# A change to a kernel

A Trainium2 kernel in Tile. Each change is traced through the code before it is run; then its result is given, and at the end why.

## The reference

~~~python
import jax, jax.numpy as jnp
from jax import lax
import numpy as np
D_MODEL = 1024
BATCH = 1
SEQ = 1024
DEPTH = 2
N_MIXERS = 2
N_ATTN_LAYERS = (DEPTH + 1) // 2
N_POOL_LAYERS = DEPTH // 2
GRID_W = 64
EPS = 1e-6
HEAD_DIM = 64
N_HEADS = D_MODEL // HEAD_DIM
N_KV_HEADS = 4
GQA_GROUP = N_HEADS // N_KV_HEADS
Q_BLOCK = 128
ROPE_THETA = 10000.0
ROPE_PAIRS = HEAD_DIM // 4
QKV_DIM = (N_HEADS + 2 * N_KV_HEADS) * HEAD_DIM
POOL_WINDOWS = (2, 4, 8, 16)
N_POOL_GROUPS = len(POOL_WINDOWS)
POOL_GROUP_W = D_MODEL // N_POOL_GROUPS
MEM_LEN = 256
X_HEADS = 4
X_HEAD_DIM = D_MODEL // X_HEADS
D_FF = 2816
CONV_W = 3
kernel_name = "hybrid_axial_gqa_pool_encoder"
def rmsnorm(x, gain):
    x32 = x.astype(jnp.float32)
    y = x32 * lax.rsqrt(jnp.mean(x32 * x32, axis=-1, keepdims=True) + EPS)
    return (y * gain.astype(jnp.float32)).astype(x.dtype)
def axial_rope_tables(seq_len):
    n_rows = seq_len // GRID_W
    row = jnp.repeat(jnp.arange(n_rows, dtype=jnp.float32), GRID_W)
    col = jnp.tile(jnp.arange(GRID_W, dtype=jnp.float32), n_rows)
    inv_freq = ROPE_THETA ** (-jnp.arange(ROPE_PAIRS, dtype=jnp.float32) / ROPE_PAIRS)
    ang = jnp.stack([row[:, None] * inv_freq, col[:, None] * inv_freq], axis=1)
    return jnp.cos(ang), jnp.sin(ang)
def apply_axial_rope(x, cos, sin):
    b, s, h, d = x.shape
    xs = x.astype(jnp.float32).reshape(b, s, h, 2, 2, ROPE_PAIRS)
    x1, x2 = xs[..., 0, :], xs[..., 1, :]
    c = cos[None, :, None]
    sn = sin[None, :, None]
    out = jnp.stack([x1 * c - x2 * sn, x2 * c + x1 * sn], axis=-2)
    return out.reshape(b, s, h, d).astype(x.dtype)
def axial_gqa_attention(h, w_qkv, q_gain, k_gain, w_o):
    b, s, _ = h.shape
    qkv = h @ w_qkv
    q_end = N_HEADS * HEAD_DIM
    k_end = q_end + N_KV_HEADS * HEAD_DIM
    q = qkv[..., :q_end].reshape(b, s, N_HEADS, HEAD_DIM)
    k = qkv[..., q_end:k_end].reshape(b, s, N_KV_HEADS, HEAD_DIM)
    v = qkv[..., k_end:].reshape(b, s, N_KV_HEADS, HEAD_DIM)
    q = rmsnorm(q, q_gain)
    k = rmsnorm(k, k_gain)
    cos, sin = axial_rope_tables(s)
    q = apply_axial_rope(q, cos, sin) * (HEAD_DIM ** -0.5)
    k = apply_axial_rope(k, cos, sin)
    n_blk = s // Q_BLOCK
    qb = q.reshape(b, n_blk, Q_BLOCK, N_KV_HEADS, GQA_GROUP, HEAD_DIM).transpose(1, 0, 3, 4, 2, 5)
    kt = k.transpose(0, 2, 1, 3)
    vt = v.transpose(0, 2, 1, 3)
    def attend_block(q_blk):
        scores = jnp.einsum('bkgqd,bksd->bkgqs', q_blk, kt).astype(jnp.float32)
        p = jax.nn.softmax(scores, axis=-1).astype(vt.dtype)
        return jnp.einsum('bkgqs,bksd->bkgqd', p, vt)
    o = lax.map(attend_block, qb)
    o = o.transpose(1, 0, 4, 2, 3, 5).reshape(b, s, N_HEADS * HEAD_DIM)
    return o @ w_o
def multiscale_pool_mixer(h, w_grp, scale):
    b, s, d = h.shape
    hg = h.astype(jnp.float32).reshape(b, s, N_POOL_GROUPS, POOL_GROUP_W)
    csum = jnp.concatenate(
        [jnp.zeros((b, 1, N_POOL_GROUPS, POOL_GROUP_W), jnp.float32), jnp.cumsum(hg, axis=1)], axis=1)
    t = jnp.arange(s)[:, None]
    win = jnp.array(POOL_WINDOWS, dtype=jnp.int32)[None, :]
    lo = jnp.clip(t - win // 2, 0, s)
    hi = jnp.clip(t + win - win // 2, 0, s)
    s_hi = jnp.take_along_axis(csum, hi[None, :, :, None], axis=1)
    s_lo = jnp.take_along_axis(csum, lo[None, :, :, None], axis=1)
    count = (hi - lo).astype(jnp.float32)[None, :, :, None]
    mixed = (s_hi - s_lo) / count - hg
    y = jnp.einsum('bsgc,gcd->bsgd', mixed, w_grp.astype(jnp.float32)).reshape(b, s, d)
    return (y * scale.astype(jnp.float32)).astype(h.dtype)
def memory_cross_attention(h, mem_n, w_q, w_kv, w_o):
    b, s, _ = h.shape
    m = mem_n.shape[1]
    q = (h @ w_q).reshape(b, s, X_HEADS, X_HEAD_DIM) * (X_HEAD_DIM ** -0.5)
    kv = mem_n @ w_kv
    k = kv[..., :D_MODEL].reshape(b, m, X_HEADS, X_HEAD_DIM)
    v = kv[..., D_MODEL:].reshape(b, m, X_HEADS, X_HEAD_DIM)
    scores = jnp.einsum('bshd,bmhd->bhsm', q, k).astype(jnp.float32)
    p = jax.nn.softmax(scores, axis=-1).astype(v.dtype)
    o = jnp.einsum('bhsm,bmhd->bshd', p, v).reshape(b, s, D_MODEL)
    return o @ w_o
def conv_gated_ffn(h, w_up, conv_w, conv_b, w_down):
    u = h @ w_up
    up = jnp.pad(u, ((0, 0), (1, 1), (0, 0)))
    u = up[:, :-2] * conv_w[0] + up[:, 1:-1] * conv_w[1] + up[:, 2:] * conv_w[2] + conv_b
    gate, val = u[..., :D_FF], u[..., D_FF:]
    return (jax.nn.silu(gate) * val) @ w_down
def setup_inputs(seed: int = 0) -> dict:
    key = jax.random.key(seed)
    ks = jax.random.split(key, 24)
    f32 = jnp.float32
    def nrm(k, shape, scale):
        return jax.random.normal(k, shape, f32) * scale
    def gain(k, shape):
        return 1.0 + 0.05 * jax.random.normal(k, shape, f32)
    na, nb = N_ATTN_LAYERS, N_POOL_LAYERS
    return {
        "x": nrm(ks[0], (BATCH, SEQ, D_MODEL), 1.0),
        "mem": nrm(ks[1], (BATCH, MEM_LEN, D_MODEL), 1.0),
        "attn_norm": gain(ks[2], (na, D_MODEL)),
        "attn_w_qkv": nrm(ks[3], (na, D_MODEL, QKV_DIM), D_MODEL ** -0.5),
        "attn_q_gain": gain(ks[4], (na, HEAD_DIM)),
        "attn_k_gain": gain(ks[5], (na, HEAD_DIM)),
        "attn_w_o": nrm(ks[6], (na, N_HEADS * HEAD_DIM, D_MODEL), (N_HEADS * HEAD_DIM) ** -0.5),
        "pool_norm": gain(ks[7], (nb, D_MODEL)),
        "pool_w": nrm(ks[8], (nb, N_POOL_GROUPS, POOL_GROUP_W, POOL_GROUP_W), POOL_GROUP_W ** -0.5),
        "pool_scale": gain(ks[9], (nb, D_MODEL)),
        "xattn_norm": gain(ks[10], (DEPTH, D_MODEL)),
        "mem_norm": gain(ks[11], (DEPTH, D_MODEL)),
        "xattn_w_q": nrm(ks[12], (DEPTH, D_MODEL, D_MODEL), D_MODEL ** -0.5),
        "xattn_w_kv": nrm(ks[13], (DEPTH, D_MODEL, 2 * D_MODEL), D_MODEL ** -0.5),
        "xattn_w_o": nrm(ks[14], (DEPTH, D_MODEL, D_MODEL), D_MODEL ** -0.5),
        "ffn_norm": gain(ks[15], (DEPTH, D_MODEL)),
        "ffn_w_up": nrm(ks[16], (DEPTH, D_MODEL, 2 * D_FF), D_MODEL ** -0.5),
        "ffn_conv_w": nrm(ks[17], (DEPTH, CONV_W, 2 * D_FF), CONV_W ** -0.5),
        "ffn_conv_b": nrm(ks[18], (DEPTH, 2 * D_FF), 0.02),
        "ffn_w_down": nrm(ks[19], (DEPTH, D_FF, D_MODEL), D_FF ** -0.5),
        "final_norm": gain(ks[20], (D_MODEL,)),
    }
def reference(x, mem, attn_norm, attn_w_qkv, attn_q_gain, attn_k_gain, attn_w_o,
              pool_norm, pool_w, pool_scale,
              xattn_norm, mem_norm, xattn_w_q, xattn_w_kv, xattn_w_o,
              ffn_norm, ffn_w_up, ffn_conv_w, ffn_conv_b, ffn_w_down,
              final_norm):
    ia = 0
    ib = 0
    for i in range(DEPTH):
        if i % N_MIXERS == 0:
            x = x + axial_gqa_attention(rmsnorm(x, attn_norm[ia]), attn_w_qkv[ia],
                                        attn_q_gain[ia], attn_k_gain[ia], attn_w_o[ia])
            ia += 1
        else:
            x = x + multiscale_pool_mixer(rmsnorm(x, pool_norm[ib]), pool_w[ib], pool_scale[ib])
            ib += 1
        x = x + memory_cross_attention(rmsnorm(x, xattn_norm[i]), rmsnorm(mem, mem_norm[i]),
                                       xattn_w_q[i], xattn_w_kv[i], xattn_w_o[i])
        x = x + conv_gated_ffn(rmsnorm(x, ffn_norm[i]), ffn_w_up[i], ffn_conv_w[i],
                               ffn_conv_b[i], ffn_w_down[i])
    return rmsnorm(x, final_norm)
_drawn_inputs = setup_inputs
def setup_inputs(seed=0):
    import zlib
    import numpy as np
    out = dict(_drawn_inputs(seed))
    spreads = {}
    factors = {'attn_norm': 8.0,
     'attn_q_gain': 8.0,
     'attn_k_gain': 8.0,
     'xattn_norm': 7.677,
     'mem_norm': 5.33,
     'ffn_conv_b': 9.59,
     'pool_norm': 3.791,
     'pool_scale': 3.934,
     'ffn_norm': 3.691}
    for name, (base, spread) in spreads.items():
        noise = np.random.default_rng([zlib.crc32(name.encode()), seed]).standard_normal(out[name].shape)
        drawn = base * np.exp(spread * noise) if base else spread * noise
        out[name] = __import__('jax').numpy.asarray(drawn.astype(out[name].dtype))
    for name, factor in factors.items():
        out[name] = (out[name] * factor).astype(out[name].dtype)
    return out
~~~

## The kernel

This version passes the check below. Parts that the changes do not touch are left out, as marked.

~~~python
from contextlib import ExitStack
from functools import partial
import numpy as np
import concourse.bass as bass
import concourse.tile as tile
from concourse import mybir
from concourse.masks import make_identity
F32 = mybir.dt.float32
F32R = mybir.dt.float32r
AF = mybir.ActivationFunctionType
OP = mybir.AluOpType
AX = mybir.AxisListType
P = 128
D = 1024
S = 1024
NT = S // P
# ... lines 17 to 21 left out
NKV = 4
# ... lines 23 to 26 left out
XH = 4
XHD = D // XH
FF = 2816
NF = FF // P
PAD = 8
PIECE = P - 2 * PAD
NPIECE = -(-S // PIECE)
LAST = S - (NPIECE - 1) * PIECE
POOL_ORDER = ((0, "rest"), (2, "stage"), (3, "split"), (5, "norm"), (1, "fetch"), (10, "go"), (6, "split2"),
              (4, "stage2"), (12, "go2"), (4, "out"), (1, "scale"), (2, "mix"), (5, "turn"))
TA, E0, ES, EN = 0, 3, 2, 3
N_SLOTS = 20
def rope_tables():
    rows = S // GRID_W
# ... lines 41 to 45 left out
    cos = np.stack([c, c], axis=2).reshape(S, HD)
    sin = np.stack([-s, s], axis=2).reshape(S, HD)
    return np.ascontiguousarray(np.concatenate([cos, sin], axis=1).astype(np.float32))
def band_table():
    t = np.arange(S)
    parts = []
    for w in WINDOWS:
        lo, hi = np.clip(t - w // 2, 0, S), np.clip(t + w - w // 2, 0, S)
        inside = (t[:, None] >= lo[None, :]) & (t[:, None] < hi[None, :])
        b = inside / (hi - lo)[None, :].astype(np.float64) - np.eye(S)
        first, last = np.zeros((P, PIECE)), np.zeros((P, LAST))
        first[PAD:] = b[:P - PAD, :PIECE]
        last[:LAST + PAD] = b[S - LAST - PAD:, S - LAST:]
        parts += [b[PIECE - PAD:2 * PIECE + PAD, PIECE:2 * PIECE], first, last]
    return np.ascontiguousarray(np.concatenate(parts, axis=1).astype(np.float32))
def skewed(n, *stages):
    for step in range(n + max(lag for lag, _ in stages)):
# ... lines 63 to 65 left out
class Slots:
# ... lines 67 to 72 left out
    def get(self):
        i = min(self.whole(), key=lambda i: max(self.freed[i, 0], self.freed[i, 1]))
        del self.freed[i, 0], self.freed[i, 1]
# ... lines 76 to 78 left out
    def get_half(self):
        h = min(self.freed, key=lambda h: (self.freed[h], (h[0], 1 - h[1]) in self.freed))
        del self.freed[h]
# ... lines 82 to 90 left out
class Seven:
    LO, HI = slice(0, 512), slice(512, 1024)
    def __init__(self, kn, w, columns, X, Xd, gain):
        self.kn, self.nc, self.R = kn, kn.nc, kn.R
        self.w, self.columns, self.X, self.Xd, self.gain = w, columns, X, Xd, gain
        self.H, self.raws, self.ops, self.bank, self.spare, self.ps, self.r = {}, {}, {}, {}, [], {}, {}
    def rows(self, t):
        self.nc.sync.dma_start(out=self.Xd[t * P:(t + 1) * P, :], in_=self.X[t])
        self.r[t] = self.kn.row_rstd(self.X[t])
    def norm(self, t):
        x = self.X[t]
        self.nc.vector.scalar_tensor_tensor(x, x, self.r.pop(t), self.gain, op0=OP.mult, op1=OP.mult)
    def turn(self, t):
        self.ps[t] = [self.kn.psB() for _ in range(2)]
        for b in range(NK):
            self.nc.tensor.transpose(self.ps[t][b // 4][:, b % 4 * P:(b % 4 + 1) * P],
                                     self.X[t][:, b * P:(b + 1) * P], self.kn.ident)
    def parts(self, name, t):
        if name not in self.H:
            self.H[name] = [self.R.get(), self.R.get()]
        return (self.R.v(s, 4)[:, :, t // 2 * P:(t // 2 + 1) * P] for s in self.H[name])
    def keep(self, name, t, src):
        self.kn.hi_lo(*self.parts(name, t), src.rearrange("p (a b) -> p a b", a=4))
    def late(self, name, t):
        lo, hi = self.LO, self.HI
        src = {"T2": self.X[t][:, hi], "T3": self.X[t][:, lo], "T4": self.X[t - 1][:, hi]}[name]
        self.keep(name, t, src)
    def sub(self, e, out, p, q):
        e.tensor_tensor(out=out, in0=p, in1=q, op=OP.subtract)
    def take1(self, t):
        nc, ps, lo, hi = self.nc, self.ps[t], self.LO, self.HI
        x, y = self.X[t - t % 2], self.X[t]
        nc.scalar.copy(y[:, lo], ps[0])
        if t % 2:
            self.sub(nc.vector, x[:, lo], ps[0], x[:, lo])
            self.sub(nc.vector, y[:, hi], ps[1], x[:, lo])
            self.sub(nc.vector, y[:, lo], ps[1], y[:, lo])
    def take2(self, t):
        nc, ps, lo, hi = self.nc, self.ps.pop(t), self.LO, self.HI
        x, y = self.X[t - t % 2], self.X[t]
        if t % 2 == 0:
            nc.scalar.copy(y[:, hi], ps[1])
            self.keep("B11", t, ps[0])
            self.keep("B21", t, ps[1])
        else:
            self.keep("T1", t, x[:, lo])
            self.keep("B22", t, ps[1])
            if t < 4:
                self.fourth(nc.gpsimd, t)
    def fourth(self, e, t):
        x, y, hi = self.X[t - 1], self.X[t], self.HI
        self.sub(e, x[:, hi], x[:, hi], y[:, hi])
    def load(self, f, js=(0, 1)):
        tiles = self.raws.setdefault(f, [])
        more = len(js) if js == (0,) else 4 - len(tiles)
        tiles.extend(self.spare.pop(0) if self.spare else self.kn.scr() for _ in range(more))
        for j in js:
            c = self.columns(f)[j]
            src = self.w[:, c:c + P].rearrange("(k p) n -> p k n", p=P)
            self.nc.sync.dma_start(out=tiles[j].rearrange("p (k n) -> p k n", k=NK), in_=src)
# ... lines 151 to 163 stand in the diff
        for name in names:
            h = self.ops[f, name] = self.R.get_half()
            self.kn.hi_lo(*self.halves(h), self.blocks(f)[name])
    def product(self, f, left, right, out, start):
        R = self.R
        ah, al = (x.rearrange("p (k n) -> p k n", k=4) for x in self.halves(self.ops[f, left]))
        bh, bl = (R.v(s, 4) for s in self.H[right])
        for k in range(4):
            self.kn.mm3(out, ah[:, k], al[:, k], bh[:, k], bl[:, k], start and k == 0, k == 3, not start)
        R.put_half(self.ops.pop((f, left)))
    @staticmethod
    def half(u, h):
        return u.rearrange("p (t h c) -> p h t c", h=2, c=P)[:, h]
    def put(self, u, h, p):
        self.nc.scalar.copy(self.half(u, h), p.rearrange("p (t c) -> p t c", c=P))
    def add(self, u, h, p):
        u = self.half(u, h)
        self.nc.vector.tensor_tensor(out=u, in0=p.rearrange("p (t c) -> p t c", c=P), in1=u, op=OP.add)
    def p2(self, f):
        x = self.kn.psA()[:, :512]
        self.product(f, "A12", "B21", x, True)
        u = self.bank[f] = {"g": self.kn.scr()}
        return lambda: self.put(u["g"], 0, x)
    def p1(self, f):
        u = self.bank[f]
        z = u["z"] = self.kn.psB()
        self.product(f, "A11", "B11", z, True)
        return lambda: self.add(u["g"], 0, z)
    def p5(self, f):
        u = self.bank[f]
        y = u["y"] = self.kn.psB()
        self.product(f, "S1", "T1", y, True)
        u["v"] = self.kn.scr()
        return lambda: self.put(u["v"], 1, y)
    def p6(self, f):
        u = self.bank[f]
        self.product(f, "S2", "T2", u["z"], False)
        return lambda: self.put(u["g"], 1, u["z"])
    def p3(self, f):
        u = self.bank[f]
        self.product(f, "S4", "B22", u["y"], False)
        return lambda: self.add(u["g"], 1, u["y"])
    def p7(self, f):
        u = self.bank[f]
        self.product(f, "S3", "T3", u["z"], False)
        return lambda: self.add(u["v"], 1, u["z"])
    def p4(self, f):
# ... lines 211 to 222 stand in the diff
            gemm(n, t)
            free(n, t)
            u = turns.get(i)
            if u is not None:
                self.turn(u)
            extras.get(i, lambda: None)()
            add(n, t)
            if n:
                self.rows(t)
            if u is not None:
                self.take1(u)
            if n:
                self.norm(t)
            if u is not None:
                self.take2(u)
        dve = self.nc.vector
        read = {2: self.p2(0), 1: self.p1(0)}
        self.turn(t)
        read[2]()
        self.take1(t)
        self.take2(t)
        split(0, "S1")
        read[2], read[0], read[5] = self.p2(1), self.p1(1), self.p5(0)
        read[2]()
        late("T2", t)
        split(0, "S2")
        read[1]()
        late("T2", 5)
        read[6] = self.p6(0)
        split(0, "S4")
        read[0]()
        late("T3", 1)
        late("T3", 3)
        read[5]()
# ... lines 257 to 296 stand in the diff
    def __init__(self, ctx, tc, a, out):
        self.ctx, self.tc, self.nc, self.a, self.out = ctx, tc, tc.nc, a, out
        pool = lambda name, **k: ctx.enter_context(tc.tile_pool(name=name, bufs=1, **k))
        self.cst = pool("cst")
        self.rp = pool("rslots")
        self.fp = pool("fp")
        self.st = pool("st")
        self.R = Slots([self.rp.tile([P, 2048], F32R, name=f"R{i}") for i in range(N_SLOTS)])
        nc = self.nc
        self.ident = self.cst.tile([P, P], F32, name="ident")
        make_identity(nc, self.ident)
        self.mh = self.cst.tile([P, 8], F32, name="mh")
        nc.vector.memset(self.mh, -0.5)
    def psA(self):
        return self.ps.tile([P, 1024], F32, name="pA", bufs=self.banks[0])
    def psB(self):
        return self.ps.tile([P, 512], F32, name="pB", bufs=self.banks[1])
    def psum(self, name, *banks):
        self.banks = banks
        self.ps = self.tc.tile_pool(name=name, bufs=1, space=bass.MemoryType.PSUM, reuse_waits="tile")
        return self.ps
    def scr(self):
        return self.fp.tile([P, 1024], F32, name="scr", bufs=6)
    def stat(self, n, name):
        return self.st.tile([P, n], F32, name=name, bufs=4)
    def hi_lo(self, hi, lo, src, scale=None):
        nc = self.nc
        if scale is None:
            nc.scalar.activation(hi, src, AF.Copy)
            nc.vector.tensor_tensor(out=lo, in0=src, in1=hi.bitcast(F32), op=OP.subtract)
        else:
            nc.scalar.activation(hi, src, AF.Copy, scale=scale)
            nc.vector.scalar_tensor_tensor(lo, src, scale, hi.bitcast(F32), op0=OP.mult, op1=OP.subtract)
    def load_w(self, hi, lo, src, a):
        rv = self.scr().rearrange("p (a b) -> p a b", a=a)
        self.nc.sync.dma_start(out=rv, in_=src)
        self.hi_lo(hi, lo, rv)
    def load_piece(self, w, c0, slots):
        src = w[:, c0:c0 + 256].rearrange("(k p) n -> p k n", p=P)
        h, l = (self.R_(s).rearrange("p (a b) -> p a b", a=8) for s in slots)
        for g in range(2):
            self.load_w(h[:, 4 * g:4 * g + 4], l[:, 4 * g:4 * g + 4], src[:, 4 * g:4 * g + 4, :], 4)
    def stage_piece(self, w, c0, slots, gs=(0, 1)):
        src = w[:, c0:c0 + 256].rearrange("(k p) n -> p k n", p=P)
        h, l = (self.R_(s).rearrange("p (a b) -> p a b", a=8) for s in slots)
        parts = []
        for g in gs:
            raw = self.scr().rearrange("p (a b) -> p a b", a=4)
            self.nc.sync.dma_start(out=raw, in_=src[:, 4 * g:4 * g + 4, :])
            parts.append(lambda raw=raw, g=g: self.hi_lo(h[:, 4 * g:4 * g + 4], l[:, 4 * g:4 * g + 4], raw))
        return parts
    def R_(self, s):
        return self.R.tiles[s] if isinstance(s, int) else s
    def load_rows(self, w, n):
        slots = [self.R.get() for _ in range(4)]
        src = w[:, n * 512:(n + 1) * 512].rearrange("(k p) n -> p k n", p=P)
        for g in range(2):
            h, l = (self.R.v(s, 4) for s in slots[2 * g:2 * g + 2])
            for k in range(2):
# ... lines 356 to 358 left out
    def bcast(self, row):
        t = self.scr()
# ... lines 361 to 363 left out
    def rstd(self, ss, n, width):
# ... lines 365 to 367 left out
        nc.gpsimd.tensor_scalar(ms, ss, 1.0 / width, EPS, op0=OP.mult, op1=OP.add)
        r = self.stat(n, "rs")[:m]
        nc.gpsimd.tensor_tensor(out=r, in0=ms, in1=self.mh[:m, :n], op=OP.pow)
        return r
    def row_rstd(self, x, junk=None):
        ss = self.stat(1, "ss")[:x.shape[0]]
        junk = self.psA() if junk is None else junk
        self.nc.scalar.activation(junk, x, AF.Square, accum_out=ss)
        return self.rstd(ss, 1, D)
    def normed(self, x, gain, dst):
        r = self.row_rstd(x, None if x is dst else dst)
        self.nc.vector.scalar_tensor_tensor(dst, x, r, gain, op0=OP.mult, op1=OP.mult)
# ... lines 380 to 399 left out
    def project(self, w, lhs, X, norm, free, ahead):
        ws = None
        go = []
        for n in range(2):
            ws = self.load_rows(w, n)
            def gemm(t):
# ... lines 406 to 409 left out
                self.nc.vector.tensor_tensor(out=x, in0=p, in1=x, op=OP.add)
                if n:
                    norm[0](t)
                    free(t)
                    if t == NT - 3:
                        go.append(ahead())
# ... lines 416 to 419 left out
            skewed(NT, (0, gemm), *([(1, turn)] if n else []))
            self.R.put(*ws)
    def norm_into(self, X, gain):
        hT, hs = [], {}
        def first(t):
            hs[t] = self.scr()
            self.normed(X[t], gain, hs[t])
        def second(t):
            if t % 4 == 0:
                hT.append([self.R.get() for _ in range(4)])
            self.transposed(hs.pop(t), self.put_T(hT[t // 4], t))
        return (first, second), hT
    def attention(self):
# ... lines 433 to 435 left out
        K = [[R.get() for _ in range(2)] for _ in range(2)]
        V = [R.get() for _ in range(2)]
        units = [(j, hh, i) for j in range(NT // 2) for hh in range(NH) for i in range(2)]
        Q, prs, OT, sums = {}, {}, [], {}
        def scores(u):
# ... lines 441 to 453 left out
            nc.vector.tensor_reduce(nm, s, axis=AX.X, op=OP.max, negate=True)
            pr = prs[u] = self.scr()
            rs = self.stat(1, "sum")
            nc.scalar.activation(pr, s, AF.Exp, bias=nm, accum_out=rs)
            ri = self.stat(1, "inv")
            nc.vector.reciprocal(ri, rs)
            nc.gpsimd.tensor_scalar(pr, pr, ri, 1.0, op0=OP.mult, op1=OP.mult)
# ... lines 461 to 463 left out
        with tc.tile_pool(name="qk", bufs=1, reuse_waits="tile") as qk, self.psum("psq", 1, 6) as self.ps:
# ... lines 465 to 468 left out
            def tables():
# ... lines 470 to 476 left out
                nc.gpsimd.tensor_scalar(gq, gq, HD ** -0.5, 1.0, op0=OP.mult, op1=OP.mult)
                tk = self.scr().rearrange("p (t i c) -> p t i c", t=NT, i=2)
                for dst, g in ((tk, gk), (tab, gq)):
                    nc.gpsimd.tensor_tensor(out=dst[:, :, 0], in0=tab[:, :, 0],
                                            in1=g[:, None, :].to_broadcast([P, NT, HD]), op=OP.mult)
                    d6, t6 = (x[:, :, 1].rearrange("p t (x i c) -> p t x i c", x=2, i=2) for x in (dst, tab))
                    g4 = g.rearrange("p (x i c) -> p x i c", x=2, i=2)
                    for x in range(2):
                        for i in range(2):
                            nc.gpsimd.tensor_tensor(out=d6[:, :, x, i], in0=t6[:, :, x, i],
                                                    in1=g4[:, None, x, 1 - i].to_broadcast([P, NT, ROPE_PAIRS]),
                                                    op=OP.mult)
                tabs["k"], tabs["q"] = tk, tab
            hT = [[R.get() for _ in range(4)] for _ in range(2)]
# ... lines 491 to 497 left out
            def head_rstd(p):
# ... lines 499 to 501 left out
                nc.vector.tensor_reduce(ss, sq.rearrange("p (h c) -> p h c", h=4), axis=AX.X, op=OP.add)
                return self.rstd(ss, 4, HD)
            def roped(p, r, tab, t):
                qn = qk.tile([P, 256], F32, name="qn", bufs=2)
                q3 = qn.rearrange("p (h c) -> p h c", h=4)
                nc.vector.tensor_tensor(out=q3, in0=p.rearrange("p (h c) -> p h c", h=4),
                                        in1=r[:, :, None].to_broadcast([P, 4, HD]), op=OP.mult)
# ... lines 509 to 512 left out
                for i in range(2):
                    nc.vector.tensor_tensor(out=b5[:, :, :, i, :], in0=q5[:, :, :, 1 - i, :],
                                            in1=s5[:, None, :, i, :].to_broadcast([P, 4, 2, ROPE_PAIRS]), op=OP.mult)
                nc.vector.tensor_tensor(out=q3, in0=q3, in1=tab[:, t, 0][:, None, :].to_broadcast([P, 4, HD]), op=OP.mult)
                nc.gpsimd.tensor_tensor(out=qn, in0=qn, in1=b, op=OP.add)
                return q3
            def split_k(kr, half):
                kst = R.hv(half)[:, :768].rearrange("p (h i c) -> p h i c", h=4, i=3)
                nc.scalar.activation(kst[:, :, 0:3:2], kr[:, :, None, :].to_broadcast([P, 4, 2, HD]), AF.Copy)
                nc.vector.tensor_tensor(out=kst[:, :, 1], in0=kr, in1=kst[:, :, 0].bitcast(F32), op=OP.subtract)
# ... lines 523 to 541 left out
            order = [(half, g) for half in range(2) for g in range(NKV)]
            items = [None] * NT + [(half, g, t) for half, g in order for t in range(4 * half, 4 * half + 4)]
            hs, ps, rs, turned = {}, {}, {}, {}
            kst = [R.get_half() for _ in range(2)]
            def load(i):
                hs[i] = self.scr()
                nc.sync.dma_start(out=hs[i], in_=xin[i * P:(i + 1) * P, :])
# ... lines 549 to 551 left out
            def turn_h(i):
                if i < NT:
                    self.transposed(hs.pop(i), self.put_T(hT[i // 4], i))
            def gemm(i):
# ... lines 556 to 570 left out
                if t % 4 == 3:
                    if ws is w0:
# ... lines 573 to 575 left out
            def rope(i):
                t = i if i < NT else items[i][2]
                turned[i] = roped(ps.pop(i)[:, :256], rs.pop(i), tabs["k" if i < NT else "q"], t)
            def split(i):
                turned[i] = split_k(turned[i], kst[i % 2]) if i < NT else split_q(turned[i])
            def turn(i):
                if i < NT:
                    turn_k(turned.pop(i), i)
                    if i == NT - 1:
                        R.put_half(*kst)
                else:
                    half, g, t = items[i]
                    turn_q(turned.pop(i), t, Q[g, half])
            def piece(n):
                sets[order[n]] = w0 if n == 0 else wk if n % 2 else wv
                return self.stage_piece(w, order[n][1] * 256, sets[order[n]])
            def step(i):
                for lag, stage in ((3, split), (2, rope)):
# ... lines 594 to 596 left out
                if 0 <= n < len(order):
                    if i % 4 == 3:
                        parts.append(piece(n))
                    elif i % 4 != 0:
                        parts[n][i % 4 - 1]()
                if 0 <= i < NT - 3:
                    load(i + 3)
# ... lines 604 to 606 left out
                if 0 <= i < len(items):
                    gemm(i)
# ... lines 609 to 613 left out
            with tc.manual_schedule():
                load(0)
# ... lines 616 to 619 left out
                load(1)
# ... lines 621 to 626 left out
                load(2)
# ... lines 628 to 633 left out
        with tc.tile_pool(name="at", bufs=1, reuse_waits="tile") as at:
# ... lines 635 to 637 left out
            def turn_p(u):
                ph, pl = parts(u)
                c = slice(u % 2 * P, (u % 2 + 1) * P)
                self.transposed(prs.pop(u), lambda g, p: self.hi_lo(ph[:, 4 * g:4 * g + 4, c], pl[:, 4 * g:4 * g + 4, c], p))
            def values(u):
# ... lines 643 to 654 left out
                if hh % 2 == 0:
                    sums[0] = at.tile([P, 256], F32, name="osum", bufs=2)
                oo = sums[0][(hh % 2) * HD:(hh % 2 + 1) * HD]
                nc.scalar.copy(oo, o[HD:])
                nc.vector.tensor_tensor(out=oo, in0=o[:HD], in1=oo, op=OP.add)
                if hh % 2:
                    hi, lo = (R.v(x, 8)[:, hh // 2] for x in OT[j])
                    nc.gpsimd.tensor_scalar(hi, sums[0], 1.0, 1.0, op0=OP.mult, op1=OP.mult)
                    nc.gpsimd.tensor_tensor(out=lo, in0=sums[0], in1=hi.bitcast(F32), op=OP.subtract)
# ... lines 664 to 669 left out
    def memory_T(self, i):
# ... lines 671 to 673 left out
        for t in range(MEM // P):
            h = self.scr()
# ... lines 676 to 725 left out
    def cross(self, i, hT, qT, ws):
# ... lines 727 to 744 left out
        def scores(t):
# ... lines 746 to 754 left out
            nc.vector.tensor_reduce(nm, s, axis=AX.X, op=OP.max, negate=True)
            pr = prs[t] = self.scr()
            p3 = pr.rearrange("p (h m) -> p h m", h=XH)
            rs = self.stat(4, "sum4")
            for h in range(XH):
                nc.scalar.activation(p3[:, h], s[:, h], AF.Exp, bias=nm[:, h:h + 1], accum_out=rs[:, h:h + 1])
            ri = self.stat(4, "inv4")
            nc.vector.reciprocal(ri, rs)
            for h in range(XH):
                nc.gpsimd.tensor_scalar(p3[:, h], p3[:, h], ri[:, h:h + 1], 1.0, op0=OP.mult, op1=OP.mult)
            if t % 4 == 3:
                R.put(*(qT[h, half] for h in range(XH)))
        def turn(t):
            if t < 2:
                PT[t] = [R.get() for _ in range(4)]
            self.transposed(prs.pop(t), self.put_T(PT[t % 2], t // 2))
        def values(half, ms):
            pt = PT[half]
            if not ms[0]:
                O.append([R.get() for _ in range(4)])
# ... lines 775 to 777 left out
                cols = slice(m * P, (m + 1) * P)
                for k in range(2):
                    bh, bl = self.blk(pt, (m // 2) * 2 + k, slice(0, 512))
                    self.mm3(p, vh[:, k, cols], vl[:, k, cols], bh, bl, k == 0, k == 1)
                h, l = self.blk(o, m, slice(0, 512))
                self.hi_lo(h, l, p)
            if ms[-1] == NK - 1:
                R.put(*pt)
        for t in range(4):
            scores(2 * t)
            memory_part(4 + t)
        for t in range(4):
            scores(2 * t + 1)
            turn(2 * t)
        values(0, (0, 1))
        turn(1)
        values(0, (2, 3))
        turn(3)
        turn(5)
        values(0, (4, 5))
        turn(7)
        values(0, (6, 7))
        values(1, range(NK))
        R.put(*kT, *v)
        return O
    def conv_table(self, i):
        nc, a = self.nc, self.a
        cw = self.scr()
        c3 = cw[:2 * NF, :512].rearrange("p (j c) -> p j c", j=4)
        nc.sync.dma_start(out=c3[:, :3], in_=a["ffn_conv_w"][i].rearrange("j (f c) -> f j c", c=P))
        nc.sync.dma_start(out=c3[:, 3], in_=a["ffn_conv_b"][i].rearrange("(f c) -> f c", c=P))
        def turn():
            cp = self.psB()[:, :4 * 2 * NF].rearrange("p (j f) -> p j f", j=4)
            for j in range(4):
                nc.tensor.transpose(cp[:, j, :], c3[:, j, :], self.ident[:2 * NF, :2 * NF])
            self.cv = self.cst.tile([P, 4, 2 * NF], F32, name="conv")
            nc.vector.tensor_copy(self.cv, cp)
        return turn
    def ffn(self, i, w, lhs, X, free, late):
        nc, R, a = self.nc, self.R, self.a
        Xd = self.tc.dram_tile([S, D], F32, name=f"Xd{i}")
        U = Seven(self, a["ffn_w_up"][i], lambda f: (f * P, (NF + f) * P), X, Xd, self.bcast(a["ffn_norm"][i]))
        def gemm(n, t):
            ps[t] = self.psB()
            for k in range(NK):
                self.mm3(ps[t], *lhs(t, k), *self.blk(ws[n], k, slice(0, 512)), k == 0, k == NK - 1)
        def add(n, t):
            x = X[t][:, n * 512:(n + 1) * 512]
            nc.vector.tensor_tensor(out=x, in0=ps.pop(t), in1=x, op=OP.add)
        def freed(n, t):
            if t == NT - 1:
                R.put(*ws[n])
            if n:
                free(t)
        ps = {}
        ws = [self.load_rows(w, n) for n in range(2)]
        return self.ffn_main(i, U, X, Xd, late, partial(U.begin, gemm, add, freed, self.conv_table(i)))
    def ffn_main(self, i, U, X, Xd, late, begin):
        nc, R = self.nc, self.R
# ... lines 837 to 862 stand in the diff
            raw = self.scr()
            nc.sync.dma_start(out=raw, in_=(G if kind == "g" else wd)[f * P:(f + 1) * P, :])
# ... lines 865 to 906 stand in the diff
        for t in range(NT):
            X[t] = free[t]
            nc.sync.dma_start(out=X[t], in_=Xd[t * P:(t + 1) * P, :])
        while first:
            operand(*first.pop(0))
        def down(t, fs):
            for n in range(2):
                p = self.psB()
                for k, f in enumerate(fs):
                    gh, gl = (R.hv(h)[:, t * P:(t + 1) * P] for h in hl["g", f])
                    dh, dl = (R.hv(h)[:, n * 512:(n + 1) * 512] for h in hl["d", f])
                    self.mm3(p, gh, gl, dh, dl, k == 0, k == len(fs) - 1)
                x = X[t][:, n * 512:(n + 1) * 512]
                nc.vector.tensor_tensor(out=x, in0=p, in1=x, op=OP.add)
        def free_round(fs):
            for f in fs:
                for kind in "gd":
                    R.put_half(*hl.pop((kind, f)))
        for r, fs in enumerate(rounds[:-1]):
            nxt = [(kind, f) for f in rounds[r + 1] for kind in ("g", "d")]
            if r == len(rounds) - 2:
                late()
            for t in range(NT):
                if nxt:
                    operand(*nxt.pop(0))
                down(t, fs)
            free_round(fs)
        return lambda t: down(t, rounds[-1]), lambda: free_round(rounds[-1])
    def pool_weights(self):
        nc, R, a = self.nc, self.R, self.a
        g8 = self.scr()
        nc.sync.dma_start(out=g8[:NK, :P], in_=a["pool_norm"][0].rearrange("(k p) -> k p", p=P))
        gp = self.psB()[:, :NK]
        nc.tensor.transpose(gp, g8[:NK, :P], self.ident[:NK, :NK])
        gain = self.st.tile([P, NK], F32, name="pgain")
        nc.vector.tensor_copy(gain, gp)
        sc = self.bcast(a["pool_scale"][0]).rearrange("p (g c) -> p g c", g=4)
        wp = [R.get(), R.get()]
        wsrc = a["pool_w"][0].rearrange("g (k p) c -> p (g k) c", p=P)
        for g in range(2):
            raw = self.scr()
            nc.sync.dma_start(out=raw.rearrange("p (b c) -> p b c", b=4), in_=wsrc[:, 4 * g:4 * g + 4, :])
            r4 = raw.rearrange("p (g k c) -> p g k c", g=2, k=2)
            for b in range(4):
                nc.vector.scalar_tensor_tensor(r4[:, b // 2, b % 2], r4[:, b // 2, b % 2], gain[:, 4 * g + b:4 * g + b + 1],
                                               sc[:, 2 * g + b // 2], op0=OP.mult, op1=OP.mult)
            self.hi_lo(R.tiles[wp[0]][:, g * 1024:(g + 1) * 1024], R.tiles[wp[1]][:, g * 1024:(g + 1) * 1024], raw)
        band = self.scr()
        nc.sync.dma_start(out=band[:, :4 * (2 * PIECE + LAST)], in_=a["band"])
        return wp, band
    def pool_mixer(self, X, wp, band, before, done, ready):
        nc, R, a = self.nc, self.R, self.a
        wh, wl = (R.v(s, 8) for s in wp)
        band = band[:, :4 * (2 * PIECE + LAST)].rearrange("p (w c) -> p w c", w=4)
        norm, hT = self.norm_into(X, self.bcast(a["xattn_norm"][1]))
        Y, mT = {}, {}
        def fetch(j):
            y = Y[j] = self.scr()
            n0, n1 = j * PIECE - PAD, min(j * PIECE + PIECE + PAD, S)
# ... lines 966 to 972 left out
        def scale(j):
# ... lines 974 to 977 left out
            nc.scalar.activation(y, y, AF.Copy, scale=rs)
        def mix(j):
            p = self.psA().rearrange("p (c n) -> p c n", c=NK)
            c0, n = {0: (PIECE, PIECE), NPIECE - 1: (2 * PIECE, LAST)}.get(j, (0, PIECE))
            y = Y.pop(j)[:rows(j)]
# ... lines 983 to 991 left out
        def out(t):
            p = self.psA()
            m = mT.pop(t)
# ... lines 995 to 999 left out
            nc.vector.tensor_tensor(out=X[t], in0=p, in1=X[t], op=OP.add)
            R.put_half(*m)
        ws, parts = [], {}
        def load(g):
            if not g:
                ws.extend((R.get(), R.get()))
            parts[g], = self.stage_piece(a["xattn_w_q"][1], 0, ws, (g,))
# ... lines 1007 to 1010 left out
        def rest(t):
            before(t)
            if t == NT - 1:
                done()
        stages = {"rest": rest, "fetch": fetch, "scale": scale, "mix": mix, "out": out, "norm": norm[0], "turn": norm[1],
                  "stage": lambda t: t == 0 and load(0), "split": lambda t: t == 0 and parts[0](),
                  "stage2": lambda t: t == 0 and load(1), "split2": lambda t: t == 0 and parts[1](),
                  "go": lambda t: t == 0 and go(0), "go2": lambda t: t == 0 and go(1)}
        with self.tc.manual_schedule():
            for step in range(NT + 8):
                for lag, stage in POOL_ORDER:
                    t = step - lag
                    if stage in ("fetch", "scale", "mix"):
# ... lines 1024 to 1027 left out
                    for j in js:
                        if 0 <= j < (NPIECE if stage in ("fetch", "scale", "mix") else NT):
# ... lines 1030 to 1032 left out
    def run(self):
        nc, R, a = self.nc, self.R, self.a
        OT = self.attention()
        xp = self.ctx.enter_context(self.tc.tile_pool(name="xres", bufs=1, reuse_waits="tile"))
        X = [xp.tile([P, D], F32, name=f"X{t}") for t in range(NT)]
# ... lines 1038 to 1041 left out
        def free(t):
# ... lines 1043 to 1049 left out
        self.project(a["attn_w_o"][0], lhs, X, norm, free, lambda: cross_ahead(0, hT))
        for i in range(2):
# ... lines 1052 to 1054 left out
            def free(t):
                if t >= NT - 2:
                    R.put(*O[t % 2])
            def late():
                if i == 0:
                    ready["pool"] = self.pool_weights()
            rest, done = self.ffn(i, a["xattn_w_o"][i], lhs, X, free, late)
            if i == 0:
                hT = self.pool_mixer(X, *ready["pool"], rest, done, ready)
            else:
                gain = self.bcast(a["final_norm"])
                def last(t):
                    h = self.scr()
                    r = self.row_rstd(X[t], h)
                    n = 2 if t == NT - 1 else 1
                    for g in range(n):
                        c = slice(g * D // n, (g + 1) * D // n)
                        nc.vector.scalar_tensor_tensor(h[:, c], X[t][:, c], r, gain[:, c], op0=OP.mult, op1=OP.mult)
# ... lines 1073 to 1077 left out
def build(shapes):
# ... lines 1079 to 1081 left out
    out = nc.dram_tensor("out_0", (1, S, D), F32, kind="ExternalOutput").ap()
# ... lines 1083 to 1094 left out
~~~

## The check

Each version is built for the chip and then run in the instruction-level simulator with its race detector on. The run must end, and the outputs must be finite and agree with the reference within bounds. A version can fail by a data race, a semaphore race, a deadlock, NaN or inf, wrong values, a read of memory that it has not written, or a refusal by the build. The simulator fills memory that was never written with NaN and refuses most reads of bytes that still belong to an earlier tile. Tile gives a tile its slot at its first write; tiles of one tag take their slots in the order in which the code first writes them, while other ready work may be reordered; a deadlock over slots is found when the kernel is built.

## Change 1, to the kernel above

~~~diff
--- before.py
+++ after.py
@@ -151,13 +151,13 @@
     def blocks(self, f):
         names = (("A11", "A12"), ("A21", "A22"), ("S1", "S2"), ("S3", "S4"))
         return {n: r[:, h * 512:(h + 1) * 512] for r, pair in zip(self.raws[f], names) for h, n in enumerate(pair)}
-    def sums(self, f, which=("S1", "S2", "S4", "S3"), e=None):
+    def sums(self, f, *which):
         b = self.blocks(f)
         how = {"S1": ("A21", "A22", OP.add), "S2": ("S1", "A11", OP.subtract), "S4": ("A12", "S2", OP.subtract),
                "S3": ("A11", "A21", OP.subtract)}
         for n in which:
             p, q, op = how[n]
-            (e or self.nc.gpsimd).tensor_tensor(out=b[n], in0=b[p], in1=b[q], op=op)
+            self.nc.vector.tensor_tensor(out=b[n], in0=b[p], in1=b[q], op=op)
     def halves(self, h):
         return self.R.hv(h)[:, :512], self.R.hv(h)[:, 512:]
     def split(self, f, *names):
@@ -211,12 +211,12 @@
         u = self.bank[f]
         self.product(f, "A22", "T4", u["z"], False)
         return lambda: self.put(u["v"], 0, u["z"])
-    def begin(self, gemm, add, free, between, gate, value):
+    def begin(self, gemm, add, free, between, gate):
         late, split = self.late, self.split
         steps = ((0, 0), (0, 2), (1, 0), (1, 2), (0, 4), (1, 4), (0, 6), (1, 6),
                  (0, 1), (1, 1), (0, 3), (1, 3), (0, 5), (0, 7), (1, 5), (1, 7))
         turns = {3: 0, 4: 2, 6: 4, 8: 6, 10: 1, 12: 3, 15: 5}
-        extras = {1: between, 2: lambda: self.load(0), 6: lambda: self.load(1, (0,)), 7: lambda: self.sums(0),
+        extras = {1: between, 2: lambda: self.load(0), 6: lambda: self.load(1, (0,)), 7: lambda: self.sums(0, "S1", "S2", "S4", "S3"),
                   14: lambda: (split(0, "A12", "A11"), late("T2", 1), late("T2", 3)),
                   15: lambda: split(1, "A12", "A11")}
         for i, (n, t) in enumerate(steps):
@@ -257,40 +257,33 @@
         read[3] = self.p3(0)
         late("T3", 5)
         late("T3", 7)
-        read[6]()
         split(0, "S3")
         self.fourth(dve, 5)
         self.fourth(dve, 7)
         self.spare.extend(self.X[j] for j in (1, 3, 5))
         self.load(1, (1,))
+        late("T4", 1)
+        read[6]()
         read[7] = self.p7(0)
-        late("T4", 1)
-        late("T4", 3)
-        read[3]()
-        late("T4", 5)
-        late("T4", 7)
+        for j in (3, 5, 7):
+            late("T4", j)
+        split(0, "A22")
         self.spare.extend(self.X[j] for j in (7, 0, 2, 4, 6))
         self.load(2)
-        split(0, "A22")
         read[7]()
+        read[3]()
         read[4] = self.p4(0)
-        self.sums(1, ("S1",), dve)
+        self.sums(1, "S1")
         split(1, "S1")
+        read[5] = self.p5(1)
+        self.sums(1, "S2")
+        split(1, "S2")
+        read[4]()
+        del self.raws[0]
         gate[0]()
-        self.sums(1, ("S2",), dve)
-        split(1, "S2")
-        read[5] = self.p5(1)
-        read[4]()
-        self.sums(1, ("S4", "S3"), dve)
+        self.sums(1, "S4", "S3")
         split(1, "S4")
-        gate[1]()
         read[5]()
-        value[0]()
-        split(1, "S3", "A22")
-        value[1]()
-        self.sums(2)
-        del self.raws[0]
-        self.done(1)
     def done(self, f):
         self.spare.extend(self.raws.pop(f)[1 if f == 1 else 0:])
 class Kernel:
@@ -837,26 +830,29 @@
         wd = self.a["ffn_w_down"][i]
         G = self.tc.dram_tile([FF, S], F32, name=f"G{i}")
         C = {}
-        def conv1(u, f):
-            c = C[f] = self.scr()
-            nc.scalar.activation(c, u, AF.Identity, scale=self.cv[:, 1, f:f + 1], bias=self.cv[:, 3, f:f + 1])
-            nc.vector.scalar_tensor_tensor(c[:, 1:], u[:, :S - 1], self.cv[:, 0, f:f + 1], c[:, 1:],
-                                           op0=OP.mult, op1=OP.add)
-        def conv2(u, f):
-            c = C[f]
-            nc.vector.scalar_tensor_tensor(c[:, :S - 1], u[:, 1:], self.cv[:, 2, f:f + 1], c[:, :S - 1],
-                                           op0=OP.mult, op1=OP.add)
-        def gate(f):
-            def finish():
-                conv2(U.bank[f]["g"], f)
-                nc.scalar.activation(C[f], C[f], AF.Silu)
-            return lambda: conv1(U.bank[f]["g"], f), finish
-        def value(f):
-            def finish():
-                c = C.pop(NF + f)
-                nc.vector.tensor_tensor(out=c, in0=c, in1=C.pop(f), op=OP.mult)
-                nc.sync.dma_start(out=G[f * P:(f + 1) * P, :], in_=c)
-            return (lambda: conv1(U.bank[f]["v"], NF + f), lambda: conv2(U.bank.pop(f)["v"], NF + f), finish)
+        def taps(name, j):
+            def centre(f):
+                u, c = U.bank[f][name], self.scr()
+                C[name, f] = c
+                nc.scalar.activation(c, u, AF.Identity, scale=self.cv[:, 1, j + f:j + f + 1],
+                                     bias=self.cv[:, 3, j + f:j + f + 1])
+            def left(f):
+                u, c = U.bank[f][name], C[name, f]
+                nc.vector.scalar_tensor_tensor(c[:, 1:], u[:, :S - 1], self.cv[:, 0, j + f:j + f + 1], c[:, 1:],
+                                               op0=OP.mult, op1=OP.add)
+            def right(f):
+                u, c = U.bank[f].pop(name), C[name, f]
+                nc.vector.scalar_tensor_tensor(c[:, :S - 1], u[:, 1:], self.cv[:, 2, j + f:j + f + 1], c[:, :S - 1],
+                                               op0=OP.mult, op1=OP.add)
+            return centre, left, right
+        G0, G1, G2 = taps("g", 0)
+        V0, V1, V2 = taps("v", NF)
+        def silu(f):
+            nc.scalar.activation(C["g", f], C["g", f], AF.Silu)
+        def gated(f):
+            c = C.pop(("v", f))
+            nc.vector.tensor_tensor(out=c, in0=c, in1=C.pop(("g", f)), op=OP.mult)
+            nc.sync.dma_start(out=G[f * P:(f + 1) * P, :], in_=c)
         rounds = [list(range(f, min(f + 4, NF))) for f in range(0, NF, 4)]
         hl = {}
         def operand(kind, f):
@@ -865,42 +861,46 @@
             hs = hl[kind, f] = [R.get_half(), R.get_half()]
             self.hi_lo(R.hv(hs[0]), R.hv(hs[1]), raw)
         first = [(kind, f) for f in rounds[0] for kind in ("g", "d")]
-        order = ("A12", "A11", "S1", "S2", "S4", "S3", "A22")
-        def pair(f):
-            left = list(order)
-            nothing = lambda: None
-            def ahead(n=1):
-                for _ in range(n):
-                    if f + 1 < NF:
-                        if left:
-                            U.split(f + 1, left.pop(0))
-                            if not left:
-                                U.done(f + 1)
-                    elif first:
-                        operand(*first.pop(0))
-            g, v, before = gate(f), value(f), value(f - 1)
-            todo = ((U.p1, before[1] if f > 1 else nothing), (U.p5, before[2]), (U.p6, nothing), (U.p3, g[0]),
-                    (U.p7, g[1]), (lambda f: U.p2(f + 1) if f + 1 < NF else nothing, nothing), (U.p4, v[0]))
-            for j, (product, then) in enumerate(todo):
-                if f > 1 or j > 1:
-                    product(f)()
-                if f + 2 < NF:
-                    if j == 0:
-                        U.load(f + 2)
-                    elif j == 5:
-                        U.sums(f + 2, ("S1", "S2"))
-                    elif j == 6:
-                        U.sums(f + 2, ("S4", "S3"))
-                ahead((1, 1, 2, 0, 1, 1, 1)[j] if 1 < f < NF - 1 else (0, 0, 1, 0, 2, 2, 2)[j] if f == 1 else j != 5)
-                then()
+        A12, A11, S1, S2, S4, S3, A22 = "A12", "A11", "S1", "S2", "S4", "S3", "A22"
+        p2 = lambda f: U.p2(f + 1)
+        def sums(*names):
+            return lambda f: f + 2 < NF and U.sums(f + 2, *names)
+        def split(*names):
+            return lambda f: f + 1 < NF and U.split(f + 1, *names)
+        def ahead(f):
             if f == NF - 1:
-                v[1]()
-                v[2]()
+                operand(*first.pop(0))
+        def load(f):
+            if f + 2 < NF:
+                U.load(f + 2)
+        def done(f):
+            if f + 1 < NF:
+                U.done(f + 1)
+        def back(what):
+            return lambda f: what(f - 1)
+        steady = ((U.p1, load, back(V1), split(A12), ahead), (U.p5, back(V2), split(A11), ahead),
+                  (U.p6, back(gated), split(S1), ahead), (U.p3, G0, split(S2), sums(S4, S3), ahead),
+                  (U.p7, G1, split(S4), ahead), (p2, G2, split(S3), silu),
+                  (U.p4, V0, split(A22), done, sums(S1, S2), ahead))
+        second = ((U.p6, lambda f: U.split(f, S3, A22), lambda f: U.done(f), back(G1)),
+                  (U.p3, back(G2), back(silu), back(V0), lambda f: U.sums(f + 1, S1, S2), split(A12)),
+                  (U.p7, back(V1), G0, split(A11)), (p2, load, back(V2), lambda f: U.sums(f + 1, S4, S3), split(S1)),
+                  (U.p4, G1, split(S2), back(gated), G2, silu, V0, split(S4, S3, A22), done, sums(S1, S2)))
+        def pair(f, todo):
+            for product, *then in todo:
+                read = product(f) if product is not p2 or f + 1 < NF else lambda: None
+                read()
+                for what in then:
+                    what(f)
         with self.tc.manual_schedule():
-            begin(gate(0), value(0))
-            for f in range(1, NF - 1):
-                pair(f)
-        pair(NF - 1)
+            begin((lambda: G0(0),))
+            pair(1, second)
+            for f in range(2, NF - 1):
+                pair(f, steady)
+        pair(NF - 1, steady)
+        V1(NF - 1)
+        V2(NF - 1)
+        gated(NF - 1)
         for s in U.H.values():
             R.put(*s)
         free = list(U.spare)
~~~

### Trace

1. Hunks in order.
- `sums` takes names as varargs and always runs on `nc.vector`.
- `begin` loses `value`. The tail reorders `late("T4", ...)`, `read[6]`, `read[3]`, `split(0, "A22")`, the sums and splits of f=1, and `p5(1)`. It ends with `sums(1, "S4", "S3")`, `split(1, "S4")`, `read[5]()`, and it drops `sums(2)`, `done(1)` and the split of S3 and A22.
- `taps`, `silu` and `gated` replace `gate` and `value`. They touch `scr` tiles and DRAM `G`.
- `pair` becomes table-driven: `second` for f=1, `steady` for f≥2. It touches the spare X tiles, `R` halves, `scr` (6 bufs), and `psA`/`psB`.

2. `sums` on the vector engine: both inputs are full-partition SBUF tiles, all starting at partition 0, fp32. This is legal, and the quadrant hazard of the Trainium skill's VectorE page needs different start quadrants. The body never uses the removed `e`.

3. PSUM order in `begin`. Does `p7(0)` accumulate into `z` after the copy of `z`? `read[6]()` now stands directly before `read[7] = self.p7(0)`, so half 1 of g gets the U6 partial. `read[3]()` adds `y` to that half after `read[6]`. `read[5]()` put `v` half 1 before `read[7]()` adds to it. `p4(0)` follows `read[7]`. The order of partial sums holds, and `p5(1)` takes a fresh `psB`.

4. Are the X tiles given away before T4 is read? `late("T4", t)` reads `X[t-1]` hi for t=1, 3, 5, 7, and all four stand before `spare.extend(7,0,2,4,6)` and `load(2)`. X1, X3 and X5 go out earlier, and their T3 reads (`late("T3", ...)`) and `fourth` come before that. This is in order.

5. Operands of f=1. A12 and A11 are split at step 15. S1 and S2 are computed and split, then S4 and S3 are computed and S4 is split. `second` starts with `p6` (S2), splits S3 and A22, then runs `p3` (S4), `p7` (S3) and `p4` (A22). Every name is present when popped.

6. Spare list by hand.
- raws[1] = [scr, X1, X3, X5].
- raws[2] = [X7, X0, X2, X4], spare [X6].
- In pair(1), `U.done(1)` gives spare [X6, X1, X3, X5].
- `load(3)` takes those: raws[3] = [X6, X1, X3, X5].
- `done(2)` returns [X7, X0, X2, X4], and `load(4)` takes those.
- The last two dones leave 8 tiles for `free[t]`. The list never runs short.

7. Sums for f=2. In pair(1), the `U.p3` entry has `U.sums(f + 1, S1, S2)` and the `p2` entry has `U.sums(f + 1, S4, S3)`. Splits of S1, S2, S4, S3 and A22 come after their sums. f=2 is right.

8. Sums for f=3. Who writes S1 to S4 of raws[3]? The last entry of pair(1) has `sums(S1, S2)`, the lambda with `f + 2`, so it is `U.sums(3, S1, S2)` after `load(3)`. S4 and S3 of 3 remain. In pair(2) the `U.p3` entry runs `sums(S4, S3)`, which is the same lambda and gives `U.sums(4, S4, S3)`. The next entry runs `split(S4)`, which is `U.split(3, S4)`, and then comes `split(S3)` for 3. No statement computed S4 or S3 for 3: pair(1) only did f+1=2, and pair(2) did 4.

9. What do those bytes hold? By `blocks`, S3 and S4 are the two halves of raws[3][3], which is X5. X5 last held S3 and S4 of f=1, written by `sums(1, "S4", "S3")`. X tiles come from one long-lived allocation and are written, so the simulator sees neither NaN nor a released tile. Products `p3(3)` and `p7(3)` therefore use column block 1's S4 and S3.

10. Middle trip, pair(2) for f=4. `load(4)` runs at p1. `sums(4, S4, S3)` at p3 computes S4 = A12 − S2, with S2 in raws[4][2] = X2, which still holds S2 of f=2. `sums(4, S1, S2)` comes only in the `U.p4` entry. So S4 of 4 is formed from the wrong S2, while S3 (A11 − A21) is right. The same happens for f=5 and every later block through f=NF−1=21. Wrong S4 enters g half 1 through U3, so gate columns for nearly all later blocks are wrong by order-one amounts, not by rounding.

11. The `scr` ring of 6 in pair(1), at the `p2` entry. Live tiles are g1 (`G1(1)` follows), v1, v0 (`back(V2)` follows), C["g",0], C["v",0] (`gated` follows) and C["g",1] (`G0` in the p7 entry). That is six, and g0 was released after `back(G2)`. The `put` of g2 needs a slot while `back(V2)` stands after it. Does this lock? The put is on ScalarE and `V2(0)` is on VectorE. `V2(0)` needs only v0, C["v",0] and `cv`, all produced earlier, so the engine queues themselves form no cycle. If `manual_schedule` fixed one order across all engines, the allocation would block; how it treats this is not shown in printed lines. The deadlock is possible, not established.

12. Elsewhere `scr` is looser. In `steady` at `U.p5`, live tiles are g_f, v_{f-1}, C["g",f-1], C["v",f-1] and v_f, five in all. At `p2`, g_f, v_f, C["g",f] and g_{f+1} make four. In `begin`, raws[0] tiles fall free after their splits, so g1, v0, C["g",0] and v1 fit.

13. `R` halves: seven names in `H` hold 14 slots, leaving 12 halves. The last pair starts with 6 operands. Each of its six `ahead` calls takes 2 after a product frees 1, ending at exactly 0 free. The call order is p1, p5, p6, p3, p7, p4, so the count fits.

14. `taps`: the columns `j + f` with j=NF match the value half. `left` and `right` follow `centre` on each tile. `G2` and `silu` precede `gated`, and the final `V1`, `V2` and `gated` close f=21. Nothing reads `bank[f]["g"]` after its pop in `right`: `U.p4` uses "z" and "v" only.

15. Weighing. The `f + 2` in `steady`'s `sums(S4, S3)` is certain on every schedule: block 3 uses stale S3/S4, and blocks 4 to 21 build S4 from an unrelated S2. All bytes read are written, live and tracked, so the forecast is finite wrong outputs. The six-slot pressure at `p2` in `second` would come earlier, as a build deadlock, only under a strict cross-engine order, and ranks second.

Verdict before the run: it gives wrong values (chance of passing: 3 in 100).

### Result

The version gave wrong values.

~~~text
output 0 (1, 1024, 1024): relative error 7.761e-01 (under 2e-2 is asked for); farthest at (0, 431, 725): -2.5434682369232178 for 2.57790470123291
~~~

## Trying a fix

Steps 8 to 10 found this fault: `sums(S4, S3)` in the `U.p3` entry of `steady` aims at `f + 2`. The stale or wrongly formed S4 and S3 operands give the relative error 7.761e-01, farthest at (0, 431, 725). The entry must aim at `f + 1`.

~~~diff
--- before.py
+++ after.py
@@ -880,5 +880,6 @@
             return lambda f: what(f - 1)
         steady = ((U.p1, load, back(V1), split(A12), ahead), (U.p5, back(V2), split(A11), ahead),
-                  (U.p6, back(gated), split(S1), ahead), (U.p3, G0, split(S2), sums(S4, S3), ahead),
+                  (U.p6, back(gated), split(S1), ahead),
+                  (U.p3, G0, split(S2), lambda f: f + 1 < NF and U.sums(f + 1, S4, S3), ahead),
                   (U.p7, G1, split(S4), ahead), (p2, G2, split(S3), silu),
                   (U.p4, V0, split(A22), done, sums(S1, S2), ahead))
~~~

S1 and S2 of block f+1 are formed at the end of the previous pair, so S4 and S3 now follow them and precede `split(S4)` and `split(S3)`. Block 2 keeps its own sums in `second`, and the guard stops after block 21. No tile or slot is added, and the unpatched version already built and ran. The remaining risk is a second value fault hidden by the first. Chance of passing: 92 in 100.

The patched version passed the check.

The run confirms the patched version as a whole; it was not run on a chip. The patch cures the fault, since S4 and S3 of block f+1 are formed after its S1 and S2 and ahead of their splits. The sums stay on `nc.vector` and the table stays. It forms S4 and S3 of a block one pair later than `f + 2` would have; S3, which reads only A11 and A21, did not itself need the wait for S1 and S2. `second` names its blocks rightly, so no other entry needs mending.

## Why change 1 failed

The rule is that a sum must follow the sums it reads and precede its own split. In `steady` S1 and S2 of block f+2 come only in the `U.p4` entry, so S4 of that block, which reads S2, can be formed in the same pair only after them; for S4 the `U.p3` entry can serve f+1 at the most. S3 reads only A11 and A21, so its `f + 2` went wrong for block 3 alone, whose S3 no entry formed.

Before the change `pair` kept this: it called `U.sums(f + 2, ("S1", "S2"))` at j=5 and `U.sums(f + 2, ("S4", "S3"))` at j=6. A chip would compute the same wrong numbers, since the program order itself reads stale sums.

The trace in hindsight. The forecast was right. Steps 8 to 10 decided it, and the tile lists of step 6 recount correctly.

Step 12 leaves g0 out of "so g1, v0, C["g",0] and v1 fit": `G1(0)` and `G2(0)` still read it, which makes five tiles. `raws[1][0]` is last read by `sums(1, "S4", "S3")` just before v1 is written, so even counting it there are six, exactly the `bufs=6` of `scr`, and the conclusion that they fit holds.

Step 11 left a doubt about six live `scr` tiles before g2 is written. Its count holds. The failing version already built with that order and the patched version keeps it, so no slot deadlock arises; that step rested on the unseen behaviour of `manual_schedule`. The halves count of step 13, 12 with 0 left, also holds.

To carry over. When a hand-pipelined loop is rewritten as a table of stages with fixed block offsets, write down for one block the pair and entry in which each intermediate is formed and consumed; in reused tiles a missed or early step leaves finite stale data that no memory check catches.
